# A change to a kernel

A Trainium2 kernel in Tile for eight cores. Each change is traced through the code before it is run; then its result is given, and at the end why.

## The inputs

From the reference program:

~~~python
D_MODEL = 1024
BATCH = 1
SEQ = 1024
DEPTH = 1
HEAD_DIM = 64
DILATIONS = (1, 4, 16)
KEYS_PER_QUERY = 128
WINDOWS = tuple(KEYS_PER_QUERY * d for d in DILATIONS)
N_GROUPS = len(DILATIONS)
HEADS_PER_GROUP = 4
ATT_HEADS = N_GROUPS * HEADS_PER_GROUP
ATT_WIDTH = ATT_HEADS * HEAD_DIM
ATT_OUT_WIDTH = HEADS_PER_GROUP * HEAD_DIM
QUERY_BLOCK = 64
N_BUCKETS = 32
MAX_DISTANCE = WINDOWS[-1]
RWKV_HEADS = D_MODEL // HEAD_DIM
RWKV_WIDTH = RWKV_HEADS * HEAD_DIM
DECAY_LORA = 64
ICLR_LORA = 64
GATE_LORA = 128
RWKV_COLS = 3 * RWKV_WIDTH + DECAY_LORA + ICLR_LORA + GATE_LORA
N_BRANCHES = 2
IN_COLS = 3 * ATT_WIDTH + RWKV_COLS + N_BRANCHES * D_MODEL
D_FF = 4 * D_MODEL
NORM_EPS = 1e-6
LN_X_EPS = 64e-5
L2_EPS = 1e-12
kernel_name = "hybrid_dilated_attn_rwkv7_gated_block"
_drawn_inputs = setup_float32
def setup_float32(seed: int = 0) -> dict:
    key = jax.random.key(0)
    ks = jax.random.split(key, 32)
    L = DEPTH
    nrm = lambda k, shape, scale: jax.random.normal(k, shape, jnp.float32) * scale
    gain = lambda k, shape: 1.0 + 0.05 * jax.random.normal(k, shape, jnp.float32)
    return {
        "x": nrm(ks[0], (BATCH, SEQ, D_MODEL), 1.0),
        "rel_bias": nrm(ks[1], (N_BUCKETS, ATT_HEADS), 0.2),
        "norm_mix_pre": gain(ks[2], (L, D_MODEL)),
        "norm_mix_post": gain(ks[3], (L, D_MODEL)),
        "norm_ffn_pre": gain(ks[4], (L, D_MODEL)),
        "norm_ffn_post": gain(ks[5], (L, D_MODEL)),
        "w_in": nrm(ks[6], (L, D_MODEL, IN_COLS), D_MODEL ** -0.5),
        "b_gate": nrm(ks[7], (L, N_BRANCHES * D_MODEL), 0.02),
        "shift_mu": jax.random.uniform(ks[8], (L, RWKV_COLS), jnp.float32),
        "w0": jax.random.uniform(ks[9], (L, RWKV_WIDTH), jnp.float32, -6.0, 1.0),
        "w_w2": nrm(ks[10], (L, DECAY_LORA, RWKV_WIDTH), 0.1 * DECAY_LORA ** -0.5),
        "a0": nrm(ks[11], (L, RWKV_WIDTH), 0.1),
        "w_a2": nrm(ks[12], (L, ICLR_LORA, RWKV_WIDTH), 0.5 * ICLR_LORA ** -0.5),
        "w_g2": nrm(ks[13], (L, GATE_LORA, RWKV_WIDTH), GATE_LORA ** -0.5),
        "k_k": 0.85 + 0.05 * jax.random.normal(ks[14], (L, RWKV_WIDTH), jnp.float32),
        "k_a": gain(ks[15], (L, RWKV_WIDTH)),
        "r_k": nrm(ks[16], (L, RWKV_HEADS, HEAD_DIM), 0.1),
        "ln_x_w": gain(ks[17], (L, RWKV_WIDTH)),
        "ln_x_b": nrm(ks[18], (L, RWKV_WIDTH), 0.02),
        "w_att_branch": nrm(ks[19], (L, ATT_OUT_WIDTH, D_MODEL), ATT_OUT_WIDTH ** -0.5),
        "w_rwkv_branch": nrm(ks[20], (L, RWKV_WIDTH, D_MODEL), RWKV_WIDTH ** -0.5),
        "w_out": nrm(ks[21], (L, D_MODEL, D_MODEL), D_MODEL ** -0.5),
        "w_ffn1": nrm(ks[22], (L, D_MODEL, D_FF), D_MODEL ** -0.5),
        "w_ffn2": nrm(ks[23], (L, D_FF, D_MODEL), D_FF ** -0.5),
    }
def setup_float32(seed=0):
    import zlib
    import numpy as np
    out = dict(_drawn_inputs(seed))
    spreads = {}
    factors = {'b_gate': 8.0, 'w_w2': 8.0, 'ln_x_b': 4.038}
    for name, (base, spread) in spreads.items():
        noise = np.random.default_rng([zlib.crc32(name.encode()), seed]).standard_normal(out[name].shape)
        drawn = base * np.exp(spread * noise) if base else spread * noise
        out[name] = __import__('jax').numpy.asarray(drawn.astype(out[name].dtype))
    for name, factor in factors.items():
        out[name] = (out[name] * factor).astype(out[name].dtype)
    return out
def setup_inputs():
    return {k: jnp.asarray(v).astype(jnp.bfloat16) for k, v in setup_float32(0).items()}
~~~

## The kernel

This version passes the check below. Parts that the changes do not touch are left out, as marked.

~~~python
import math
import ml_dtypes
import numpy as np
import concourse.bass as bass
from concourse import mybir
BF = mybir.dt.bfloat16
F32 = mybir.dt.float32
ACTF = mybir.ActivationFunctionType
ALU = mybir.AluOpType
AX = mybir.AxisListType
GROUPS = [list(range(8))]
C8 = ("core_a", "core_b", "hbm")
NEG = -1.0e30
DILS = (1, 4, 16)
STARTS = [0, 1, 2, 3, 4, 5, 6, 7, 8, 9, 10, 11, 12, 13, 14, 15, 16, 22, 30, 40, 54, 73, 99,
          134, 182, 246, 332, 450, 609, 825, 1117, 1513]
LVEC = (1280, 384, 384)
def input_shard_spec():
    return {
        "w0": (None, C8),
        "a0": (None, C8),
        "w_w2": (None, None, C8),
# ... lines 23 to 35 left out
    def lvl(b):
        return (((r // (2 * b)) == (c // (2 * b))) & ((r // b) % 2 == 0) & ((c // b) % 2 == 1)).astype(np.float32)
    def lvl_t(b):
        return (((r // (2 * b)) == (c // (2 * b))) & ((r // b) % 2 == 1) & ((c // b) % 2 == 0)).astype(np.float32)
    same = (i[:, None] // 64) == (i[None, :] // 64)
# ... lines 41 to 74 left out
def kernel(tc, ins, outs):
    nc = tc.nc
    pe, act, dve, pool, sp = nc.tensor, nc.scalar, nc.vector, nc.gpsimd, nc.sync
    PS = bass.MemoryType.PSUM
# ... lines 79 to 83 left out
    bias_dram = nc.dram_tensor("bias_vecs", [1, sum(LVEC)], BF)
    from contextlib import ExitStack
    with ExitStack() as ctx:
        cp = ctx.enter_context(tc.tile_pool(name="const", bufs=1))
        wp = ctx.enter_context(tc.tile_pool(name="wbig", bufs=4, side="right"))
        psa = ctx.enter_context(tc.tile_pool(name="psa", bufs=2, space=PS))
        psb = ctx.enter_context(tc.tile_pool(name="psb", bufs=3, space=PS))
        psc = ctx.enter_context(tc.tile_pool(name="psc", bufs=1, space=PS))
        def A():
            return psa.tile([128, 1024], F32, name="pa", tag="pa")
        def B(dt=F32):
            return psb.tile([128, 512] if dt is F32 else [128, 1024], dt, name="pb", tag="pb")
        p2 = ctx.enter_context(ExitStack())
        pp = p2.enter_context(tc.tile_pool(name="rw", bufs=1))
        p1 = ctx.enter_context(ExitStack())
        rp = p1.enter_context(tc.tile_pool(name="prep", bufs=1, side="right"))
        xp = p2.enter_context(tc.tile_pool(name="proj", bufs=1))
        p0 = ExitStack()
        x0 = p0.enter_context(tc.tile_pool(name="xload", bufs=1))
        def coll(*pairs):
            outs_ = [p[0] for p in pairs]
            with tc.collective(replica_groups=GROUPS, shared_outs=outs_, sems=1) as cc:
                (rsem,) = cc.sems
                inc = 0
                for o, i, kw in pairs:
                    inc += cc.remote_dma_broadcast_einops(o, i, remote_sem=rsem, **kw)
                cc.wait_inc(rsem, inc, acquire=outs_)
        warm = cp.tile([128, 128], BF, name="warm")
        pool.memset(warm[:], 0.0)
        mhalf = cp.tile([128, 16], F32, name="mhalf")
        pool.memset(mhalf[:], -0.5)
        pw = cp.tile([128, 1], F32, name="pw")
        pool.memset(pw[:], 1.0)
        pool.tensor_tensor(pw[:], pw[:], mhalf[:, 0:1], ALU.pow)
        wps = psb.tile([128, 512], F32, name="pb", tag="pb")
        for _ in range(40):
            pe.matmul(wps[:, 0:128], warm[:], warm[:], start=True, stop=True)
        lnb10 = cp.tile([128, 1], F32, name="lnb10")
        pool.memset(lnb10[:], 10.0 * math.log(2.0))
        rstm = rp.tile([128, 512], BF, name="rstm")
        pool.memset(rstm[:], 1.0)
        pool.memset(rstm[:].rearrange("p (c t) -> p c t", t=64)[:, :, 0:1], 0.0)
        EL = rp.tile([128, 16, 66], BF, name="EL")
        pool.memset(EL[:, :, 0:1], 1.0)
        NCC = 4 * 128 + 11 * 64 + 8
        cst = cp.tile([128, NCC], BF, name="cst")
        sp.dma_start(out=cst[:, 0:128], in_=c_const[:, 0:128])
        prow1 = cp.tile([8, 128], BF, name="prow1")
        pool.dma_start(out=prow1[:], in_=ins["norm_mix_pre"][0, :].rearrange("(a b) -> a b", a=8))
        xt = [x0.tile([128, 1024], BF, name=f"x{n}") for n in range(8)]
# ... lines 134 to 137 left out
        GC = R0 + 3328
        prow = cp.tile([28, 128], BF, name="prow")
# ... lines 140 to 150 left out
        wl = xp.tile([128, 8, 256], BF, name="wl")
        sp.dma_start(out=wl[:], in_=w_in[0, :, R0 + 3072:R0 + 3328].rearrange("(k p) c -> p k c", p=128))
        sp.dma_start(out=cst[:, 128:], in_=c_const[:, 128:])
        wr = xp.tile([128, 3, 8, 128], BF, name="wr")
        for j in (1, 0, 2):
            sp.dma_start(out=wr[:, j], in_=w_in[0, :, bass.ds(pid * 128 + R0 + j * 1024, 128)].rearrange("(k p) c -> p k c", p=128))
        relb = cp.tile([33, 3], BF, name="relb")
# ... lines 158 to 160 left out
        oh = [x0.tile([33, 1024], BF, name="oh0", tag="oh", bufs=1), x0.tile([33, 1024], BF, name="oh1", tag="oh1", bufs=1)]
# ... lines 162 to 165 left out
        def K(i):
            return cst[:, 512 + i * 64:512 + (i + 1) * 64]
# ... lines 168 to 172 left out
        wlo2 = cp.tile([128, 128], BF, name="wlo2")
        sp.dma_start(out=wlo2[0:64, :], in_=ins["w_w2"][0, :, :])
        sp.dma_start(out=wlo2[64:128, :], in_=ins["w_a2"][0, :, :])
        wg2 = cp.tile([128, 128], BF, name="wg2")
        sp.dma_start(out=wg2[:], in_=ins["w_g2"][0, :, :])
        wg = xp.tile([128, 8, 256], BF, name="wg")
        sp.dma_start(out=wg[:], in_=w_in[0, :, bass.ds(pid * 256 + GC, 256)].rearrange("(k p) c -> p k c", p=128))
        AORD = [(0, 0), (0, 1), (0, 2), (1, 1), (1, 2), (1, 0), (2, 1), (2, 2), (2, 0)]
        wa = xp.tile([128, 8, 576], BF, name="wa")
# ... lines 182 to 184 left out
        lnwb = cp.tile([128, 2, 128], BF, name="lnwb")
# ... lines 186 to 188 left out
        def wtile(pl, src, kk):
            t = pl.tile([128, kk, 4096 // kk], BF, name="wb", tag="wb")
            sp.dma_start(out=t[:], in_=src.rearrange("(k p) c -> p k c", p=128))
            return t
# ... lines 193 to 197 left out
        def wload(pl, n):
            for _ in range(n):
                wts.append(wtile(pl, *wsrc[len(wts)]))
        ssq = cp.tile([128, 9], F32, name="ssq")
        rst = cp.tile([128, 9], F32, name="rst")
        def rsq(dst, src, n, eps):
            pool.tensor_scalar(dst, src, 1.0 / 1024, eps, ALU.mult, ALU.add)
            pool.tensor_tensor(dst, dst, mhalf[:, 0:n], ALU.pow)
        hT = xp.tile([128, 8, 1024], BF, name="hT")
        diag = x0.tile([128, 8, 128], BF, name="diag")
        lnw_ = cp.tile([128, 1], F32, name="lnwarm")
# ... lines 209 to 211 left out
        gmix = cp.tile([128, 8], F32, name="gmix")
        dve.tensor_copy(gmix[:], pt1[:, 0:8])
        for _ in range(44):
# ... lines 215 to 225 left out
        def evac_scaled(i, out, in_, scale_ap):
            if i % 2 == 0:
                act.activation(out, in_, ACTF.Copy, scale=scale_ap)
            else:
                dve.tensor_scalar(out, in_, scale_ap, None, ALU.mult)
# ... lines 231 to 240 left out
        par_t = cp.tile([128, 28], F32, name="par_t")
        dve.tensor_copy(par_t[:], pt[:, 0:28])
        omu = cp.tile([128, 5], F32, name="omu")
        dve.tensor_scalar(omu[:], par_t[:, 0:5], -1.0, 1.0, ALU.mult, ALU.add)
        hb = cp.tile([128, 2], F32, name="hb")
        dve.tensor_scalar(hb[:], par_t[:, 5:7], 0.5, None, ALU.mult)
        hbg = cp.tile([128, 2], F32, name="hbg")
        dve.tensor_scalar(hbg[:], par_t[:, 26:28], 0.5, None, ALU.mult)
        kac = cp.tile([128, 2], F32, name="kac")
# ... lines 250 to 252 left out
        hrk = cp.tile([128, 2], BF, name="hrk")
        dve.tensor_scalar(hrk[:], hind, par_t[:, 9:10], None, ALU.mult)
        HT = [slice(0, 512), slice(512, 1024)]
        def shift(src, mi, out, hf):
            o = out if out.shape[1] == 512 else out[:, HT[hf]]
            f1 = rp.tile([128, 512], BF, name="f1", tag="f1", bufs=3)
            act.activation(f1[:], src[hf], ACTF.Copy, scale=omu[:, mi:mi + 1])
            dve.scalar_tensor_tensor(o[:, 1:512], src[hf][:, 0:511], par_t[:, mi:mi + 1], f1[:, 1:512], ALU.mult, ALU.add)
            if hf == 0:
                pool.tensor_copy(o[:, 0:1], f1[:, 0:1])
            else:
                dve.scalar_tensor_tensor(o[:, 0:1], src[0][:, 511:512], par_t[:, mi:mi + 1], f1[:, 0:1], ALU.mult, ALU.add)
        def proj(w):
            ts = [A()[:, 0:512], B()[:]]
            for nf in range(2):
                for k in range(8):
                    pe.matmul(ts[nf], w[:, k], hT[:, k, HT[nf]], start=(k == 0), stop=(k == 7))
            return ts
        def T2(name):
            return rp.tile([128, 1024], BF, name=name)
        def tmp(name, dt=BF):
            return rp.tile([128, 512] if dt is BF else [128, 1024], dt, name=name, tag="tmp" if dt is BF else "tmpf", bufs=11 if dt is BF else 3)
        kx, vx = T2("kx"), T2("vx")
        hs = range(2)
        AR = pp.tile([128, 8, 2, 128], BF, name="AR")
        EmL, ta, btl, ktl, rk, sg = T2("EmL"), T2("ta"), T2("btl"), T2("ktl"), T2("rk"), T2("sg")
        eLC = pp.tile([128, 16], F32, name="eLC")
# ... lines 280 to 290 left out
        for hf in hs:
            ss = psc.tile([128, 512], F32, name="pc", tag="pc")
# ... lines 293 to 301 left out
        for i, parts in enumerate((((0, 0, 512), (0, 512, 512)), ((0, 0, 256), (1, 256, 256), (1, 512, 128), (2, 640, 384)))):
            bvec = x0.tile([1, 1024], BF, name="bvec", tag="bvec", bufs=2)
            for nf in range(2):
                ps = psc.tile([128, 512], F32, name="pc", tag="pc")
# ... lines 306 to 328 left out
        for hf in hs:
# ... lines 330 to 339 left out
            def ar(i):
                return AR[:, bs, i, :].rearrange("p b (c t) -> p b c t", t=64)
            def b3(ap):
                return ap.rearrange("p (b c t) -> p b c t", c=2, t=64)
            def el(off):
                return EL[:].rearrange("p (b c) t -> p b c t", c=2)[:, bs, :, off:off + 64]
# ... lines 346 to 354 left out
        v1 = rp.tile([128, 1024], BF, name="v1")
# ... lines 356 to 358 left out
        lsend = rp.tile([128, 128], BF, name="lsend")
        p0.close()
        p3 = p2.enter_context(tc.tile_pool(name="units", bufs=1))
        bt12 = {}
        def bt0_load(r, a):
            t = pp.tile([128, 640], BF, name="bt0", tag="bt0", bufs=4)
            n0 = 512 + 128 * a
            sp.dma_start(out=t[:, 0:n0], in_=bass.AP(bias_dram, 131 - 128 * a - 2 * r, [[4, 128], [1, n0]]))
            return t
        for a in range(2):
            n1 = 128 + 128 * a
            t = pp.tile([128, 2, n1], BF, name=f"bt12_{a}")
# ... lines 371 to 375 left out
        def hown(k):
            return hT[:, k, :].rearrange("p (i r q) -> p r i q", r=2, q=2)[:, :, :, bass.ds(par, 1)]
        def attn_proj(c0, m, scale, name):
            ps = A()
            for k in range(8):
                pe.matmul(ps[0:m, 0:512].rearrange("p (r i) -> p r i", r=2), wa[:, k, c0:c0 + m], hown(k)[:, :, :, 0], start=(k == 0), stop=(k == 7))
            ts = []
            for i, sc in enumerate(scale):
                t = pp.tile([64, 512], BF, name=f"{name}{i}")
                act.activation(t[:], ps[64 * i:64 * i + 64, 0:512], ACTF.Copy, scale=sc)
                ts.append(t)
            return ts
        q0, q1 = attn_proj(0, 128, (0.125, 0.125), "t1")
        q2, k1 = attn_proj(128, 128, (0.125, 1.0), "t2")
        def U(name):
            return p3.tile([128, 16, 64], BF, name=name, tag="u", bufs=14)
        def K4(name, shape, dt=BF):
            return p3.tile(shape, dt, name=name, tag="k4", bufs=4)
        H = [slice(0, 64), slice(64, 128)]
        def m2(mask2, n):
            return mask2.rearrange("p (a c) -> p a c", a=1).broadcast_to([128, n, mask2.shape[1]])
        def uv(t, h):
            return t[:].rearrange("p (b h) c -> p b h c", h=2)[:, :, h, :]
        def v3(ap, n):
            return ap.rearrange("p (b c) -> p b c", b=n)
        btl_b = lambda b: btl[:, b * 128:(b + 1) * 128]
        ktl_b = lambda b: ktl[:, b * 128:(b + 1) * 128]
        QB = [range(0, 4), range(4, 8)]
        QS = [slice(0, 4), slice(4, 8)]
        QU = [slice(0, 8), slice(8, 16)]
        Nm, T_, TT_, RB = U("Nm"), U("T_"), U("TT_"), U("RB")
        Bt = K4("Bt", [128, 16, 128])
        KR = K4("KR", [128, 16, 2, 64])
        vt, be, ke = U("vt"), U("be"), U("ke")
        flq = lambda tl, q: tl[:, QU[q], :].rearrange("p b c -> p (b c)")
        for q in range(2):
# ... lines 412 to 418 left out
            psn = [B(), psc.tile([128, 512], F32, name="pc", tag="pc")]
# ... lines 420 to 430 left out
        def premask(lv):
            t = U("NL")
            for q in range(2):
                (dve if lv == 2 else pool).tensor_tensor(t[:, QU[q]], Nm[:, QU[q]], m2(m_lvl[lv], 8), ALU.mult)
            return t
        NLn = premask(2)
        ps = B()
# ... lines 438 to 440 left out
        lrec = rp.tile([128, 8, 128], BF, name="lrec")
        AG = dict(repeat="R p f -> S p R f")
        coll((lrec[:], lsend[:], AG))
        lr1 = [lrec[:, 0:4].rearrange("p r f -> p (r f)"), lrec[:, 4:8].rearrange("p r f -> p (r f)")]
        v12 = pp.tile([128, 4, 128], BF, name="v12")
        v0 = pp.tile([128, 8, 64], BF, name="v0")
        k0 = pp.tile([64, 1024], BF, name="k0")
        k2_ = pp.tile([64, 512], BF, name="k2_")
        def vproj():
            ps = A()
            for nf in range(2):
                for k in range(8):
                    pe.matmul(ps[:, HT[nf]], wa[:, k, 256:384], hT[:, k, HT[nf]], start=(k == 0), stop=(k == 7))
            act.activation(k0[:], ps[64:128, :], ACTF.Copy)
            act.activation(k2_[:].rearrange("p (r i) -> p r i", r=2), ps[0:64, :].rearrange("p (i r q) -> p r i q", r=2, q=2)[:, :, :, bass.ds(par, 1)][:, :, :, 0], ACTF.Copy)
            yield
            ps = A()
            for r in range(2):
                for a in range(2):
                    for k in range(8):
                        j = r * 2 + a
                        pe.matmul(ps[:, j * 128:(j + 1) * 128], hown(k)[:, r, a * 128:(a + 1) * 128, 0], wa[:, k, 384:512], start=(k == 0), stop=(k == 7))
            act.activation(v12[:].rearrange("p a b -> p (a b)"), ps[:, 0:512], ACTF.Copy)
            yield
            for n in range(8):
                for k in range(8):
                    pe.matmul(ps[:, 512 + n * 64:512 + (n + 1) * 64], hT[:, k, n * 128:(n + 1) * 128], wa[:, k, 512:576], start=(k == 0), stop=(k == 7))
            act.activation(v0[:].rearrange("p a b -> p (a b)"), ps[:, 512:1024], ACTF.Copy)
            yield
        oT = pp.tile([64, 8, 2, 32], BF, name="oT")
        def att_tile(r, a):
# ... lines 472 to 493 left out
            mx = pp.tile([128, 4], F32, name="mx", tag="mx", bufs=2)
            P = pp.tile([128, 1152], BF, name="P", tag="P", bufs=1)
            sm = pp.tile([128, 4], F32, name="sm", tag="sm", bufs=2)
# ... lines 497 to 511 left out
            PT = pp.tile([128, 9, 128], BF, name="PT", tag="PT", bufs=1)
            pt_ = psa.tile([128, 2048], BF, name="pt", tag="pa")
# ... lines 514 to 532 left out
        gsend = pp.tile([128, 8, 2, 128], BF, name="gsend")
        def gate(j):
            ps = A()
            for nf in range(2):
                for k in range(8):
                    pe.matmul(ps[:, HT[nf]], wg[:, k, j * 128:(j + 1) * 128], hT[:, k, HT[nf]], start=(k == 0), stop=(k == 7))
                    if k == 7:
                        act.activation(gsend[:, nf * 4:nf * 4 + 4, j, :], ps[:, HT[nf]].rearrange("p (s f) -> p s f", s=4), ACTF.Tanh, scale=0.5, bias=hbg[:, j:j + 1])
                    yield
        for hf in hs:
            lo = 1 - hf
            pool.tensor_tensor(v1[:, hf * 512 + lo:hf * 512 + 512], v1[:, hf * 512 + lo:hf * 512 + 512], vraw[:, hf * 512 + lo - 1:hf * 512 + 511], ALU.add)
        def side_work(q):
            psn = [B(), B()]
            for b in QB[q]:
                for h in range(2):
                    for c in range(2):
                        pe.matmul(psn[h][H[c], (b % 4) * 128:(b % 4 + 1) * 128], ktl_b(b)[H[h], H[c]], AR[H[h], b, :, H[c]], start=True, stop=True, skip_group_check=True)
            for h in range(2):
                act.activation(KR[:].rearrange("p (b h) a c -> p b h (a c)", h=2)[:, QS[q], h, :], v3(psn[h][:], 4), ACTF.Copy)
            pool.tensor_tensor(KR[:, QU[q], 0, :], KR[:, QU[q], 0, :], m2(m_upneg, 8), ALU.mult)
            pool.tensor_tensor(KR[:, QU[q], 1, :], KR[:, QU[q], 1, :], m2(m_upinc, 8), ALU.mult)
            pool.tensor_tensor(RB[:, QU[q]], RB[:, QU[q]], m2(m_upinc, 8), ALU.mult)
            yield
            for src, dst in ((lambda b: vx[:, b * 128:(b + 1) * 128], vt), (lambda b: AR[:, b, 0, :], None), (btl_b, be), (ktl_b, ke)):
                ps = B(BF)
                for j, b in enumerate(QB[q]):
                    pe.transpose(ps[:, j * 128:(j + 1) * 128], src(b), ident)
                if dst is None:
                    act.activation(Bt[:, QU[q], 0:64], ps[:, 0:512].rearrange("p (u i) -> p u i", i=64), ACTF.Copy, scale=-1.0)
                else:
                    act.activation(flq(dst, q), ps[:, 0:512], ACTF.Copy)
                yield
            ps = B()
            for j in range(8):
                u = q * 8 + j
                for c in range(2):
                    pe.matmul(ps[H[c], j * 64:(j + 1) * 64], KR[H[c], u, 0, :], vt[H[c], u, :], start=True, stop=True, skip_group_check=True)
            act.activation(Bt[:, QU[q], 64:128], v3(ps[:], 8), ACTF.Copy)
            yield
        def both(*gens):
            gens = list(gens)
            while gens:
                for g in list(gens):
                    try:
                        next(g)
                        yield
                    except StopIteration:
                        gens.remove(g)
        def serial(*gens):
            for g in gens:
                yield from g
        def fill(g, n=1):
            for _ in range(n):
                next(g, None)
        back = both(serial(side_work(0), side_work(1)), serial(vproj(), att_tile(0, 0), att_tile(1, 0), att_tile(0, 1)))
        last = att_tile(1, 1)
        gates = serial(gate(0), gate(1))
        for lv in (2, 4, 8, 16, 32):
            NL = NLn
            NLn = premask(2 * lv) if lv < 32 else None
            G = U("G")
            Tn = U("Tn") if lv < 32 else None
            TTn = U("TTn")
            for q in range(2):
                ps = B()
                for j in range(8):
                    u = q * 8 + j
                    for c in range(2):
                        pe.matmul(ps[H[c], j * 64:(j + 1) * 64], NL[H[c], u, :], TT_[H[c], u, :], start=True, stop=True, skip_group_check=True)
                act.activation(flq(G, q), ps[:], ACTF.Copy)
            fill(back, 2)
            for q in range(2):
                ps = B()
                for j in range(8):
                    u = q * 8 + j
                    for c in range(2):
                        pe.matmul(ps[H[c], j * 64:(j + 1) * 64], T_[H[c], u, :], G[H[c], u, :], start=True, stop=True, skip_group_check=True)
                dve.tensor_tensor(flq(TTn, q), ps[:], flq(TT_, q), ALU.add)
                if Tn is not None:
# ... lines 613 to 624 left out
            T_, TT_ = Tn, TTn
            if lv == 16:
# ... lines 627 to 633 left out
                bon = p3.tile([128, 16], F32, name="bon")
# ... lines 635 to 639 left out
                for hf in range(2):
                    gps = B()
                    for j in range(4):
                        b = hf * 4 + j
                        pe.matmul(gps[:, j * 128:(j + 1) * 128], sg[:, b * 128:(b + 1) * 128], wg2[:], start=True, stop=True)
                    act.activation(r8(gt)[:, QS[hf], :], v3(gps[:], 4), ACTF.Copy)
                pool.tensor_tensor(pre[:], pre[:], gt[:], ALU.mult)
                pool.tensor_tensor(r8(lg), r8(gt), m2(lnw, 8), ALU.mult)
        p1.close()
        wpb = ctx.enter_context(tc.tile_pool(name="wbigb", bufs=5, side="right"))
        watt = wpb.tile([64, 4, 1024], BF, name="watt", tag="wb")
        sp.dma_start(out=watt[:], in_=ins["w_att_branch"][0, :, :].rearrange("(h p) c -> p h c", p=64))
        wload(wpb, 4)
        x_own = wpb.tile([128, 1024], BF, name="x_own", bufs=1)
        act.dma_start(out=x_own[:], in_=ins["x"][0, bass.ds(pid * 128, 128), :])
        gpost = wpb.tile([128, 2, 1024], BF, name="gpost", bufs=1)
        act.dma_start(out=gpost[:, 0], in_=ins["norm_mix_post"][0:1, :].broadcast_to([128, 1024]))
        act.dma_start(out=gpost[:, 1], in_=ins["norm_ffn_post"][0:1, :].broadcast_to([128, 1024]))
        fill(back, 99)
        PQ = K4("PQ", [128, 16, 128])
        Ms = U("Ms")
        De = K4("De", [128, 16, 64], F32)
        S = U("S")
        pool.memset(S[:, 0, :], 0.0)
        Rp = p3.tile([128, 8, 128], BF, name="Rp", tag="u", bufs=14)
        yi = K4("yi", [128, 8, 2, 64], F32)
        for q in range(2):
            for r in range(2):
                ps = B()
                for j in range(4):
                    u = q * 8 + r * 4 + j
                    for c in range(2):
                        pe.matmul(ps[H[c], j * 128:(j + 1) * 128], TT_[H[c], u, :], Bt[H[c], u, :], start=True, stop=True, skip_group_check=True)
                o = PQ[:, q * 8 + r * 4:q * 8 + r * 4 + 4, :].rearrange("p b c -> p (b c)")
                if r == 0:
                    act.activation(o, ps[:], ACTF.Copy)
                else:
                    dve.tensor_copy(o, ps[:])
            psm = [B(), B()]
            for b in QB[q]:
                col = slice((b % 4) * 64, (b % 4) * 64 + 64)
                for h in range(2):
                    for c in range(2):
                        pe.matmul(psm[c][H[h], col], PQ[H[c], 2 * b + h, 0:64], be[H[c], 2 * b + h, :], start=True, stop=True, skip_group_check=True)
            for c in range(2):
                act.activation(Ms[:].rearrange("p (b c) j -> p b c j", c=2)[:, QS[q], c, :], v3(psm[c][:, 0:256], 4), ACTF.Copy)
            psd = [B(), B()]
            for b in QB[q]:
                col = slice((b % 4) * 64, (b % 4) * 64 + 64)
                for h in range(2):
                    for c in range(2):
                        pe.matmul(psd[c][H[h], col], be[H[c], 2 * b + h, :], PQ[H[c], 2 * b + h, 64:128], start=True, stop=False, skip_group_check=True)
                    for c in range(2):
                        pe.matmul(psd[c][H[h], col], ke[H[c], 2 * b + h, :], vt[H[c], 2 * b + h, :], start=False, stop=True, skip_group_check=True)
            for c in range(2):
                e = eLC[:].rearrange("p (b c) -> p b c", c=2)[:, QS[q], c:c + 1].broadcast_to([128, 4, 64])
                dve.tensor_tensor(De[:].rearrange("p (b c) i -> p b c i", c=2)[:, QS[q], c, :], v3(psd[c][:, 0:256], 4), e, ALU.mult)
        def ry(q):
            psr = [B(), B()]
            for b in QB[q]:
                col = slice((b % 4) * 64, (b % 4) * 64 + 64)
                for h in range(2):
                    for c in range(2):
                        pe.matmul(psr[c][H[h], col], PQ[H[c], 2 * b + h, 0:64], RB[H[c], 2 * b + h, :], start=True, stop=True, skip_group_check=True)
            for c in range(2):
                dve.tensor_tensor(Rp[:, QS[q], H[c]], v3(psr[c][:, 0:256], 4), AR[:, QS[q], 1, H[c]], ALU.add)
            psy = [B(), B()]
            for b in QB[q]:
                col = slice((b % 4) * 64, (b % 4) * 64 + 64)
                for h in range(2):
                    u = 2 * b + h
                    for c in range(2):
                        pe.matmul(psy[h][H[c], col], RB[H[c], u, :], PQ[H[c], u, 64:128], start=True, stop=False, skip_group_check=True)
                    for c in range(2):
                        pe.matmul(psy[h][H[c], col], KR[H[c], u, 1, :], vt[H[c], u, :], start=False, stop=True, skip_group_check=True)
            for h in range(2):
                act.activation(yi[:, QS[q], h, :], v3(psy[h][:, 0:256], 4), ACTF.Copy)
        st = p3.tile([128, 16, 6], F32, name="st")
        mv = p3.tile([128, 16, 2], F32, name="mv")
        rr = p3.tile([128, 16], F32, name="rr")
        yn, orw = U("yn"), U("orw")
        nmr = p3.tile([128, 16], F32, name="nmr")
        def post_a(b0, b1):
            us = slice(2 * b0, 2 * b1)
            nb_ = b1 - b0
            psy = [B(), B()]
            for b in range(b0, b1):
                for h in range(2):
                    for c in range(2):
                        pe.matmul(psy[h][H[c], (b - b0) * 64:(b - b0 + 1) * 64], Rp[H[h], b, H[c]], S[H[h], 2 * b + c, :], start=True, stop=True, skip_group_check=True)
            for h in range(2):
                dve.tensor_tensor(yi[:, b0:b1, h, :], yi[:, b0:b1, h, :], v3(psy[h][:, 0:nb_ * 64], nb_), ALU.add)
            for b in range(b0, b1):
                for h in range(2):
                    u = b * 2 + h
                    dve.bn_stats(st[:, u, :], yi[:, b, h, :])
                    dve.bn_aggr(mv[:, u, :], st[:, u, :])
            pool.tensor_scalar(rr[:, us], mv[:, us, 1], 1.0, 64e-5, ALU.mult, ALU.add)
            pool.tensor_tensor(rr[:, us], rr[:, us], mhalf[:, 0:2 * nb_], ALU.pow)
        def post_b(b0, b1):
            us = slice(2 * b0, 2 * b1)
            dve.scalar_tensor_tensor(nmr[:, us], mv[:, us, 0], -1.0, rr[:, us], ALU.mult, ALU.mult)
            for b in range(b0, b1):
                for h in range(2):
                    u = b * 2 + h
                    if h == 0:
                        dve.tensor_scalar(yn[:, u, :], yi[:, b, h, :], mv[:, u, 0:1], rr[:, u:u + 1], ALU.subtract, ALU.mult)
                    else:
                        act.activation(yn[:, u, :], yi[:, b, h, :], ACTF.Identity, scale=rr[:, u:u + 1], bias=nmr[:, u:u + 1])
            dve.tensor_tensor(yn[:, us, :], yn[:, us, :], lg[:, us, :], ALU.mult)
            dve.tensor_tensor(orw[:, us, :], yn[:, us, :], pre[:, us, :], ALU.add)
        cps = psc.tile([128, 8, 64], F32, name="pc", tag="pc")
        dve.tensor_copy(S[:, 1, :], De[:, 0, :])
        for c in range(1, 15):
            ps = cps[:, c % 8, :]
            for h in range(2):
                pe.matmul(ps[H[h]], Ms[H[h], c, :], S[H[h], c, :], start=True, stop=True, skip_group_check=True)
            dve.scalar_tensor_tensor(De[:, c, :], S[:, c, :], eLC[:, c:c + 1], De[:, c, :], ALU.mult, ALU.add)
            if c % 2 == 0:
                fill(last)
            else:
                fill(gates)
            dve.scalar_tensor_tensor(S[:, c + 1, :], ps, eLC[:, c:c + 1], De[:, c, :], ALU.mult, ALU.add)
            if c in (2, 4):
                ry(c // 2 - 1)
            for f, at, b0, b1 in ((post_a, 7, 0, 4), (post_b, 10, 0, 4), (post_a, 10, 4, 6), (post_b, 13, 4, 6), (post_a, 12, 6, 7),
                                  (post_b, 14, 6, 7), (post_a, 14, 7, 8), (post_b, 14, 7, 8)):
                if at == c:
                    f(b0, b1)
        fill(last, 9)
        oall = cp.tile([64, 8, 64], BF, name="oall")
        A2A = dict(rearrange="R p S f -> S p R f")
        coll((oall[:], oT[:].rearrange("p s r i -> p s (r i)"), A2A))
        rall = cp.tile([128, 8, 128], BF, name="rall")
        coll((rall[:], orw[:].rearrange("p (b h) i -> p b (h i)", h=2), A2A))
        fill(gates, 99)
        thg = cp.tile([128, 16, 128], BF, name="thg")
        coll((thg[:].rearrange("p (r j) f -> p r (j f)", j=2), gsend[:].rearrange("p s j f -> p s (j f)"), A2A))
        att_n = cp.tile([64, 4, 128], BF, name="att_n")
        for h in range(4):
            act.activation(att_n[:, h, :].rearrange("k (i r p) -> k p r i", r=2, p=2),
                             oall[:, 2 * h:2 * h + 2, :].rearrange("k p (r i) -> k p r i", r=2), ACTF.Copy)
        m0 = thg[:, 0:8]
        pa = A()
        for m in range(8):
            for h in range(4):
                pe.matmul(pa[:, m * 128:(m + 1) * 128], watt[:, h, m * 128:(m + 1) * 128], att_n[:, h, :], start=(h == 0), stop=(h == 3))
        fl2 = lambda ap: ap.rearrange("p a b -> p (a b)")
        dve.scalar_tensor_tensor(fl2(m0), fl2(thg[:, 0:8]), 1.0, pa[:], ALU.add, ALU.mult)
        p2.close()
        wp2 = ctx.enter_context(tc.tile_pool(name="wbig2", bufs=11, side="right"))
# ... lines 791 to 793 left out
        tp = ctx.enter_context(tc.tile_pool(name="tail", bufs=1))
        rT = tp.tile([128, 8, 128], BF, name="rT")
# ... lines 796 to 803 left out
        mT = tp.tile([128, 8, 128], BF, name="mT")
        for m4 in range(4):
# ... lines 806 to 811 left out
            m1 = tp.tile([128, 256], BF, name="m1", tag="m1", bufs=2)
# ... lines 813 to 818 left out
        tst = tp.tile([128, 16], F32, name="tst")
        jk = fl2(rT[:])
        def col(i):
            return tst[:, i:i + 1]
        pog = tp.tile([128, 1024], BF, name="pog")
        def sq_and_gain(ps, g, out, i):
            for nf in range(2):
                act.activation(jk[:, HT[nf]], ps[:, HT[nf]], ACTF.Square, accum_out=col(i + nf))
                dve.tensor_tensor(out[:, HT[1 - nf]], ps[:, HT[1 - nf]], gpost[:, g, HT[1 - nf]], ALU.mult)
            dve.tensor_tensor(col(i), col(i), col(i + 1), ALU.add)
# ... lines 829 to 831 left out
        dg2 = tp.tile([128, 128], BF, name="dg2")
        dve.tensor_scalar(dg2[:], ident, col(2), 0.5, ALU.mult, ALU.mult)
        h2T = tp.tile([128, 8, 128], BF, name="h2T")
        for k4 in range(2):
# ... lines 836 to 846 left out
        x1 = tp.tile([128, 1024], F32, name="x1")
# ... lines 848 to 854 left out
        hff = tp.tile([128, 32, 128], BF, name="hff")
        for j in range(8):
# ... lines 857 to 860 left out
            rl = tp.tile([128, 512], BF, name="rl", tag="rl", bufs=2)
# ... lines 862 to 867 left out
        pfg = tp.tile([128, 1024], F32, name="pfg")
# ... lines 869 to 873 left out
        for nf in range(2):
            dve.scalar_tensor_tensor(res[:, nf], pfg[:, HT[nf]], col(11), x1[:, HT[nf]], ALU.mult, ALU.add)
            every = wp.tile([128, 8, 512], BF, name="every", tag="wb")
# ... lines 877 to 880 left out
~~~

## The check

Each version is built for the chip and then run in the instruction-level simulator with its race detector on. The run must end, and the outputs must be finite and agree with the reference within bounds. A version can fail by a data race, a semaphore race, a deadlock, NaN or inf, wrong values, a read of memory that it has not written, or a refusal by the build. The simulator fills memory that was never written with NaN and refuses most reads of bytes that still belong to an earlier tile. Tile gives a tile its slot at its first write; tiles of one tag take their slots in the order in which the code first writes them, while other ready work may be reordered; a deadlock over slots is found when the kernel is built.

## Change 1, to the kernel above

~~~diff
--- before.py
+++ after.py
@@ -585,8 +585,7 @@
         def fill(g, n=1):
             for _ in range(n):
                 next(g, None)
-        back = both(serial(side_work(0), side_work(1)), serial(vproj(), att_tile(0, 0), att_tile(1, 0), att_tile(0, 1)))
-        last = att_tile(1, 1)
+        back = both(serial(side_work(0), side_work(1)), serial(vproj(), att_tile(0, 0), att_tile(1, 0), att_tile(0, 1), att_tile(1, 1)))
         gates = serial(gate(0), gate(1))
         for lv in (2, 4, 8, 16, 32):
             NL = NLn
@@ -662,111 +661,147 @@
         S = U("S")
         pool.memset(S[:, 0, :], 0.0)
         Rp = p3.tile([128, 8, 128], BF, name="Rp", tag="u", bufs=14)
-        yi = K4("yi", [128, 8, 2, 64], F32)
-        for q in range(2):
-            for r in range(2):
-                ps = B()
-                for j in range(4):
-                    u = q * 8 + r * 4 + j
-                    for c in range(2):
-                        pe.matmul(ps[H[c], j * 128:(j + 1) * 128], TT_[H[c], u, :], Bt[H[c], u, :], start=True, stop=True, skip_group_check=True)
-                o = PQ[:, q * 8 + r * 4:q * 8 + r * 4 + 4, :].rearrange("p b c -> p (b c)")
-                if r == 0:
-                    act.activation(o, ps[:], ACTF.Copy)
-                else:
-                    dve.tensor_copy(o, ps[:])
-            psm = [B(), B()]
-            for b in QB[q]:
-                col = slice((b % 4) * 64, (b % 4) * 64 + 64)
-                for h in range(2):
-                    for c in range(2):
-                        pe.matmul(psm[c][H[h], col], PQ[H[c], 2 * b + h, 0:64], be[H[c], 2 * b + h, :], start=True, stop=True, skip_group_check=True)
-            for c in range(2):
-                act.activation(Ms[:].rearrange("p (b c) j -> p b c j", c=2)[:, QS[q], c, :], v3(psm[c][:, 0:256], 4), ACTF.Copy)
-            psd = [B(), B()]
-            for b in QB[q]:
-                col = slice((b % 4) * 64, (b % 4) * 64 + 64)
-                for h in range(2):
-                    for c in range(2):
-                        pe.matmul(psd[c][H[h], col], be[H[c], 2 * b + h, :], PQ[H[c], 2 * b + h, 64:128], start=True, stop=False, skip_group_check=True)
-                    for c in range(2):
-                        pe.matmul(psd[c][H[h], col], ke[H[c], 2 * b + h, :], vt[H[c], 2 * b + h, :], start=False, stop=True, skip_group_check=True)
-            for c in range(2):
-                e = eLC[:].rearrange("p (b c) -> p b c", c=2)[:, QS[q], c:c + 1].broadcast_to([128, 4, 64])
-                dve.tensor_tensor(De[:].rearrange("p (b c) i -> p b c i", c=2)[:, QS[q], c, :], v3(psd[c][:, 0:256], 4), e, ALU.mult)
-        def ry(q):
-            psr = [B(), B()]
-            for b in QB[q]:
-                col = slice((b % 4) * 64, (b % 4) * 64 + 64)
-                for h in range(2):
-                    for c in range(2):
-                        pe.matmul(psr[c][H[h], col], PQ[H[c], 2 * b + h, 0:64], RB[H[c], 2 * b + h, :], start=True, stop=True, skip_group_check=True)
-            for c in range(2):
-                dve.tensor_tensor(Rp[:, QS[q], H[c]], v3(psr[c][:, 0:256], 4), AR[:, QS[q], 1, H[c]], ALU.add)
-            psy = [B(), B()]
-            for b in QB[q]:
-                col = slice((b % 4) * 64, (b % 4) * 64 + 64)
+        orw, yn = U("orw"), U("yn")
+        st = p3.tile([128, 16, 6], F32, name="st")
+        mv = p3.tile([128, 16, 2], F32, name="mv")
+        rr = p3.tile([128, 16], F32, name="rr")
+        nmr = p3.tile([128, 16], F32, name="nmr")
+        ysb = {}
+        quad = {}
+        def cb(ap):
+            return ap.rearrange("p (b c) j -> p c b j", c=2)
+        def pq_mm(i):
+            quad[i] = B()
+            for j in range(4):
+                u = i * 4 + j
+                for c in range(2):
+                    pe.matmul(quad[i][H[c], j * 128:(j + 1) * 128], TT_[H[c], u, :], Bt[H[c], u, :], start=True, stop=True, skip_group_check=True)
+        def pq_evac(i):
+            o = PQ[:, i * 4:i * 4 + 4, :].rearrange("p b c -> p (b c)")
+            if i == 0:
+                act.activation(o[:, 0:256], quad[i][:, 0:256], ACTF.Copy)
+                dve.tensor_copy(o[:, 256:512], quad[i][:, 256:512])
+            else:
+                act.activation(o, quad[i][:], ACTF.Copy)
+        def qv(i, k):
+            return quad[i][:].rearrange("p (c k b j) -> p k c b j", c=2, k=4, b=2)[:, k]
+        def qs(i, k, c, b):
+            o = c * 512 + k * 128 + (b % 2) * 64
+            return quad[i][:, o:o + 64]
+        def md_mm(i):
+            quad[i] = A()
+            for b in (2 * i, 2 * i + 1):
                 for h in range(2):
                     u = 2 * b + h
                     for c in range(2):
-                        pe.matmul(psy[h][H[c], col], RB[H[c], u, :], PQ[H[c], u, 64:128], start=True, stop=False, skip_group_check=True)
+                        pe.matmul(qs(i, 0, c, b)[H[h]], PQ[H[c], u, 0:64], be[H[c], u, :], start=True, stop=True, skip_group_check=True)
+            for b in (2 * i, 2 * i + 1):
+                for h in range(2):
+                    u = 2 * b + h
                     for c in range(2):
-                        pe.matmul(psy[h][H[c], col], KR[H[c], u, 1, :], vt[H[c], u, :], start=False, stop=True, skip_group_check=True)
+                        pe.matmul(qs(i, 1, c, b)[H[h]], be[H[c], u, :], PQ[H[c], u, 64:128], start=True, stop=False, skip_group_check=True)
+                    for c in range(2):
+                        pe.matmul(qs(i, 1, c, b)[H[h]], ke[H[c], u, :], vt[H[c], u, :], start=False, stop=True, skip_group_check=True)
+        def md_evac(i):
+            cs = slice(4 * i, 4 * i + 4)
+            act.activation(cb(Ms[:, cs]), qv(i, 0), ACTF.Copy)
+            dve.tensor_tensor(cb(De[:, cs]), qv(i, 1), cb(eLC[:, cs].rearrange("p (c o) -> p c o", o=1)).broadcast_to([128, 2, 2, 64]), ALU.mult)
+        def r_mm(i):
+            for b in (2 * i, 2 * i + 1):
+                for h in range(2):
+                    u = 2 * b + h
+                    for c in range(2):
+                        pe.matmul(qs(i, 2, c, b)[H[h]], PQ[H[c], u, 0:64], RB[H[c], u, :], start=True, stop=True, skip_group_check=True)
+        def r_evac(i):
+            bs = slice(2 * i, 2 * i + 2)
+            v = lambda ap: ap.rearrange("p b (c t) -> p c b t", c=2)
+            dve.tensor_tensor(v(Rp[:, bs, :]), qv(i, 2), v(AR[:, bs, 1, :]), ALU.add)
+        yis = {}
+        def y_mm(b):
+            if b == 0:
+                ysb[0], ysb[1] = B(), B()
+            col = slice(b * 64, b * 64 + 64)
             for h in range(2):
-                act.activation(yi[:, QS[q], h, :], v3(psy[h][:, 0:256], 4), ACTF.Copy)
-        st = p3.tile([128, 16, 6], F32, name="st")
-        mv = p3.tile([128, 16, 2], F32, name="mv")
-        rr = p3.tile([128, 16], F32, name="rr")
-        yn, orw = U("yn"), U("orw")
-        nmr = p3.tile([128, 16], F32, name="nmr")
-        def post_a(b0, b1):
-            us = slice(2 * b0, 2 * b1)
-            nb_ = b1 - b0
-            psy = [B(), B()]
-            for b in range(b0, b1):
+                u = 2 * b + h
+                for c in range(2):
+                    pe.matmul(ysb[h][H[c], col], RB[H[c], u, :], PQ[H[c], u, 64:128], start=True, stop=False, skip_group_check=True)
+                for c in range(2):
+                    pe.matmul(ysb[h][H[c], col], KR[H[c], u, 1, :], vt[H[c], u, :], start=False, stop=True, skip_group_check=True)
+        def y_evac(i):
+            yis[i] = pp.tile([128, 2, 2, 64], F32, name="yi", tag="bt0", bufs=4)
+            for h in range(2):
+                act.activation(yis[i][:, :, h, :], v3(ysb[h][:, i * 128:i * 128 + 128], 2), ACTF.Copy)
+        def yv(u):
+            return yis[u // 4][:, u // 2 % 2, u % 2, :]
+        def post_mm(b):
+            if b == 0:
+                ysb[2] = A()
+            for h in range(2):
+                for c in range(2):
+                    o = h * 512 + b * 64
+                    pe.matmul(ysb[2][H[c], o:o + 64], Rp[H[h], b, H[c]], S[H[h], 2 * b + c, :], start=True, stop=True, skip_group_check=True)
+        def y_add(b0, b1):
+            v = yis[b0 // 2][:, b0 % 2:b0 % 2 + b1 - b0].rearrange("p b h i -> p h b i")
+            dve.tensor_tensor(v, v, ysb[2][:].rearrange("p (h b i) -> p h b i", h=2, i=64)[:, :, b0:b1], ALU.add)
+        micro = []
+        def pop(n):
+            for _ in range(min(n, len(micro))):
+                micro.pop(0)()
+        def post(b0, b1, late):
+            u0, u1 = 2 * b0, 2 * b1
+            us = slice(u0, u1)
+            micro.append(lambda: y_add(b0, b1))
+            for u in range(u0, u1):
+                micro.append(lambda u=u: dve.bn_stats(st[:, u, :], yv(u)))
+                micro.append(lambda u=u: dve.bn_aggr(mv[:, u, :], st[:, u, :]))
+            def scale():
+                pool.tensor_scalar(rr[:, us], mv[:, us, 1], 1.0, 64e-5, ALU.mult, ALU.add)
+                pool.tensor_tensor(rr[:, us], rr[:, us], mhalf[:, 0:u1 - u0], ALU.pow)
+                if not late:
+                    pool.tensor_scalar(nmr[:, us], mv[:, us, 0], -1.0, None, ALU.mult)
+                    pool.tensor_tensor(nmr[:, us], nmr[:, us], rr[:, us], ALU.mult)
+                    for u in range(u0, u1):
+                        act.activation(yn[:, u, :], yv(u), ACTF.Identity, scale=rr[:, u:u + 1], bias=nmr[:, u:u + 1])
+                    pool.tensor_tensor(yn[:, us, :], yn[:, us, :], lg[:, us, :], ALU.mult)
+                    pool.tensor_tensor(orw[:, us, :], yn[:, us, :], pre[:, us, :], ALU.add)
+            micro.append(scale)
+            if late:
+                for u in range(u0, u1):
+                    micro.append(lambda u=u: dve.scalar_tensor_tensor(yn[:, u, :], yv(u), mv[:, u, 0:1], lg[:, u, :], ALU.subtract, ALU.mult))
+                for u in range(u0, u1):
+                    micro.append(lambda u=u: dve.scalar_tensor_tensor(orw[:, u, :], yn[:, u, :], rr[:, u:u + 1], pre[:, u, :], ALU.mult, ALU.add))
+        EN = mybir.EngineType
+        with tc.manual_schedule(engines={EN.PE, EN.DVE, EN.Activation}):
+            pq_mm(0)
+            pq_evac(0)
+            md_mm(0)
+            md_evac(0)
+            cps = psc.tile([128, 8, 64], F32, name="pc", tag="pc")
+            dve.tensor_copy(S[:, 1, :], De[:, 0, :])
+            pe_work = {1: (lambda: r_mm(0), lambda: pq_mm(1)), 2: (lambda: md_mm(1),), 3: (lambda: r_mm(1), lambda: y_mm(0)),
+                       4: (lambda: y_mm(1), lambda: pq_mm(2)), 5: (lambda: post_mm(0), lambda: post_mm(1)),
+                       6: (lambda: md_mm(2),), 7: (lambda: r_mm(2), lambda: y_mm(2)), 8: (lambda: y_mm(3), lambda: pq_mm(3)),
+                       9: (lambda: post_mm(2), lambda: post_mm(3)), 10: (lambda: md_mm(3),),
+                       11: (lambda: r_mm(3), lambda: y_mm(4)), 12: (lambda: y_mm(5), lambda: post_mm(4), lambda: post_mm(5)),
+                       13: (lambda: y_mm(6), lambda: y_mm(7)), 14: (lambda: post_mm(6),)}
+            evac = {1: (lambda: r_evac(0), lambda: pq_evac(1)), 2: (lambda: md_evac(1),), 3: (lambda: r_evac(1),),
+                    4: (lambda: pq_evac(2),), 5: (lambda: y_evac(0), lambda: post(0, 2, False)), 6: (lambda: md_evac(2),), 7: (lambda: r_evac(2),),
+                    8: (lambda: pq_evac(3),), 9: (lambda: y_evac(1), lambda: post(2, 4, False)), 10: (lambda: md_evac(3),), 11: (lambda: r_evac(3),),
+                    12: (lambda: y_evac(2), lambda: post(4, 6, True)), 13: (lambda: y_evac(3),), 14: (lambda: post(6, 7, True),)}
+            for c in range(1, 15):
+                ps = cps[:, c % 8, :]
                 for h in range(2):
-                    for c in range(2):
-                        pe.matmul(psy[h][H[c], (b - b0) * 64:(b - b0 + 1) * 64], Rp[H[h], b, H[c]], S[H[h], 2 * b + c, :], start=True, stop=True, skip_group_check=True)
-            for h in range(2):
-                dve.tensor_tensor(yi[:, b0:b1, h, :], yi[:, b0:b1, h, :], v3(psy[h][:, 0:nb_ * 64], nb_), ALU.add)
-            for b in range(b0, b1):
-                for h in range(2):
-                    u = b * 2 + h
-                    dve.bn_stats(st[:, u, :], yi[:, b, h, :])
-                    dve.bn_aggr(mv[:, u, :], st[:, u, :])
-            pool.tensor_scalar(rr[:, us], mv[:, us, 1], 1.0, 64e-5, ALU.mult, ALU.add)
-            pool.tensor_tensor(rr[:, us], rr[:, us], mhalf[:, 0:2 * nb_], ALU.pow)
-        def post_b(b0, b1):
-            us = slice(2 * b0, 2 * b1)
-            dve.scalar_tensor_tensor(nmr[:, us], mv[:, us, 0], -1.0, rr[:, us], ALU.mult, ALU.mult)
-            for b in range(b0, b1):
-                for h in range(2):
-                    u = b * 2 + h
-                    if h == 0:
-                        dve.tensor_scalar(yn[:, u, :], yi[:, b, h, :], mv[:, u, 0:1], rr[:, u:u + 1], ALU.subtract, ALU.mult)
-                    else:
-                        act.activation(yn[:, u, :], yi[:, b, h, :], ACTF.Identity, scale=rr[:, u:u + 1], bias=nmr[:, u:u + 1])
-            dve.tensor_tensor(yn[:, us, :], yn[:, us, :], lg[:, us, :], ALU.mult)
-            dve.tensor_tensor(orw[:, us, :], yn[:, us, :], pre[:, us, :], ALU.add)
-        cps = psc.tile([128, 8, 64], F32, name="pc", tag="pc")
-        dve.tensor_copy(S[:, 1, :], De[:, 0, :])
-        for c in range(1, 15):
-            ps = cps[:, c % 8, :]
-            for h in range(2):
-                pe.matmul(ps[H[h]], Ms[H[h], c, :], S[H[h], c, :], start=True, stop=True, skip_group_check=True)
-            dve.scalar_tensor_tensor(De[:, c, :], S[:, c, :], eLC[:, c:c + 1], De[:, c, :], ALU.mult, ALU.add)
-            if c % 2 == 0:
-                fill(last)
-            else:
-                fill(gates)
-            dve.scalar_tensor_tensor(S[:, c + 1, :], ps, eLC[:, c:c + 1], De[:, c, :], ALU.mult, ALU.add)
-            if c in (2, 4):
-                ry(c // 2 - 1)
-            for f, at, b0, b1 in ((post_a, 7, 0, 4), (post_b, 10, 0, 4), (post_a, 10, 4, 6), (post_b, 13, 4, 6), (post_a, 12, 6, 7),
-                                  (post_b, 14, 6, 7), (post_a, 14, 7, 8), (post_b, 14, 7, 8)):
-                if at == c:
-                    f(b0, b1)
-        fill(last, 9)
+                    pe.matmul(ps[H[h]], Ms[H[h], c, :], S[H[h], c, :], start=True, stop=True, skip_group_check=True)
+                dve.scalar_tensor_tensor(De[:, c, :], S[:, c, :], eLC[:, c:c + 1], De[:, c, :], ALU.mult, ALU.add)
+                for f in pe_work[c]:
+                    f()
+                dve.scalar_tensor_tensor(S[:, c + 1, :], ps, eLC[:, c:c + 1], De[:, c, :], ALU.mult, ALU.add)
+                for f in evac.get(c, ()):
+                    f()
+                pop(3 if c < 14 else 0)
+            post_mm(7)
+            post(7, 8, True)
+            pop(99)
         oall = cp.tile([64, 8, 64], BF, name="oall")
         A2A = dict(rearrange="R p S f -> S p R f")
         coll((oall[:], oT[:].rearrange("p s r i -> p s (r i)"), A2A))
~~~

### Trace

1. Diff in order.
   - `back` gains `att_tile(1, 1)`; `last` goes.
   - `yi` leaves tag `k4` for four `yis` tiles of tag `bt0` in `pp`.
   - `orw, yn` swap declaration order (tag `u`).
   - The two-half loop over q becomes quads of four u: `pq_mm` (tag `pb`), and `md_mm`/`r_mm` sharing one `A()` (tag `pa`, two banks).
   - `y_mm` uses two `B()` for all b; `post_mm` uses one `A()` for all b.
   - `post` queues closures in `micro`.
   - The block runs under `tc.manual_schedule` for PE, DVE and Activation.
   - `fill(last)` and `fill(gates)` leave the loop; `fill(gates, 99)` stays.

2. Is `att_tile(1, 1)` finished before `oT` is sent? `fill(back, 99)` runs ahead of the block. `side_work` yields 6 times per q, so 12; `vproj` yields 3. The removed calls were 7 `fill(last)` plus `fill(last, 9)`, enough for a tile of at most 16 steps. On that measure back needs at most 15 + 64 = 79 steps, under 99. The body of `att_tile` is partly left out. Nothing printed still names `last`.

3. Do the new names get values before use? `quad[i]` is a `B()` from `pq_mm(i)`, then an `A()` from `md_mm(i)`. For i=0: pq, pq_evac, md, md_evac before the loop, r_mm and r_evac at c=1. For i=1: pq at 1, md at 2, r at 3. For i=2: 4, 6, 7. For i=3: 8, 10, 11. Each `pq_evac(i)` comes before its rebind and each `r_evac(i)` after `r_mm(i)`, so the views match the 1024-column tile.

4. Chain operands. `md_evac(i)` writes Ms and De at indices 4i..4i+3. The chain meets index 1 after md_evac(0), 4 after the evacuation at c=2, 8 after c=6, 12 after c=10, and 14 is within the last group. `S[:, 1, :]` is copied from `De[:, 0, :]` after md_evac(0). No read runs ahead of its writer.

5. Index layout. `qs` places (c,k,b) at c*512 + k*128 + (b%2)*64. `qv` splits 1024 as c=2, k=4, b=2, j=64 and yields p c b j. `cb(Ms[:, cs])` also gives p c b j with index 2b+c. For i=1, b=3, c=1 the column is 512+64 and the target is local 2*1+1=3, that is index 7 = 2*3+1. eLC becomes [128,2,2,1], broadcast to 64: the factor of the same index. Rp's view `p b (c t) -> p c b t` agrees with the old `H[c]` slices.

6. PSUM accumulation. Can a `start=True` break an open group? In `md_mm`, for each (b,h), the two starts go to bank c=0 and bank c=1, then the two accumulations follow at the same places. No other start reaches those banks between them, and the k=0 products are finished. The Trainium skill's PSUM page says `first_mm` clears bits over the whole bank on the written quadrants, not data. So later `r_mm` or `y_mm` starts leave finished columns readable. In `y_mm(b)`, the starts for c=0 and c=1 share bank h but sit on partitions 0–63 and 64–127, different quadrants, and both accumulations come before the next b. Groups are intact.

7. Row tiles. `md_mm` and `r_mm` take row half H[c] and write bank c: different row tiles go to different banks. `post_mm` takes H[h] and writes bank h. `pq_mm`, `y_mm` and the chain write one bank from both row halves, but the output halves differ, so the quadrants differ. The skill's PSUM page measures the TensorE collision on one bank × quadrant, which is not formed.

8. ACT and DVE on one bank: `pq_evac(0)` splits one bank between `act.activation(o[:, 0:256]...` and `dve.tensor_copy(o[:, 256:512]...`, and `md_evac` reads k=0 on ACT and k=1 on DVE in the same banks. Reads colliding would be an error by that page. Both accesses are to a single tile, and same-bank accesses of two engines within a tensor are ordered by the framework's bank tracker when dependencies are recorded. A fixed issue order supplies no dependency of its own, but nothing printed removes the tracker. These pairs are ordered, and so are `y_evac` against later `y_mm` and `y_add` against later `post_mm`.

9. Slots of `pa`, two. quad0 and quad1 take both. `ysb[2]` at c=5 needs one: quad0's last read is `r_evac(0)` at c=1. quad2 at c=6 takes quad1's slot (last read c=3). quad3 at c=10 takes quad2's (last read c=7), while `ysb[2]` keeps its own to the end. Strict rotation would give quad3 the slot of `ysb[2]`; slots come from a free pool, so the free one is taken.

10. Slots of `pb`, three. quad0, quad1, then `ysb[0]`, `ysb[1]` at c=3 when both quads have been evacuated; quad2 at c=4 takes the third, evacuated at c=4; quad3 at c=8 takes it again. Every needed release precedes its first write in code order, so the fixed engine order makes no cycle.

11. Tag `bt0`, four slots of 1280 bytes; `yi` is 4*64*4 = 1024 bytes. Its old tiles are read by attention, exhausted by `fill(back, 99)`. Four `yis` fill at most four slots. The `bt0_load` calls are left out.

12. Tag `u`, 14 slots. At yn and orw, the live tiles are RB, vt, be, ke, TT_, Ms, S, Rp, yn and orw, ten, plus lg and pre if they share the tag: twelve. Their declarations are left out. First writes run S, Ms, Rp, yn, orw. Does TT_ held until c=8 exhaust it? Not at twelve.

13. The output side. `y_evac(0)` at c=5 follows y_mm(0), y_mm(1) (c=3, 4); y_evac(1) at 9 follows 7, 8; y_evac(2) at 12 follows 11, 12; y_evac(3) at 13 follows y_mm(6), y_mm(7). `post_mm(0)`, `post_mm(1)` at c=5 read S 0..3 with S up to 5 written. At c=9, S 4..7 with 9 written. At c=12, S 8..11 with 12 written. At 14, S 12, 13; after the loop, S 14, 15. Rp for b=6, 7 exists since c=11.

14. `micro` order. post(0,2) queues 1+8+1 = 10, drained 3,3,3,1 at c=5..8. post(2,4) drains 3,3,3 at c=9..11, its `scale` at 12, then two of post(4,6)'s 18, leaving 16; three more go at 13. At 14 nothing pops, and `pop(99)` takes 13+10+10 = 33. Loop closures bind `u=u`; b0 and us belong to each call. `y_add(6,7)` uses `yis[3][:, 0:1]`, `y_add(7,8)` uses `[:, 1:2]`. All 16 u reach orw.

15. Algebra and operands. Late: (y−mean)*lg, then *rr + pre, equal to the old form. Early: y*rr − mean*rr, *lg, + pre. Each DVE instruction has at most one PSUM input (qv with eLC or AR, `ysb[2]` with yis), and Pool touches only SBUF. The [2,2,64] views have three free dimensions, which the 3-D layout of tensor_tensor holds.

16. The riskiest new access is quad3's `A()` beside the long-lived `ysb[2]`, closed by `r_evac(2)` at c=7 ahead of `md_mm(3)` at c=10. Remaining doubt lies in left-out lines and in the scheduling context itself. No fault follows from the printed lines; the forecast is a pass.

Verdict before the run: it passes the check (chance of passing: 77 in 100).

### Result

The version passed the check.

## Why change 1 passed

A near version deadlocked:

~~~text
concourse.bass_interp.DeadlockException: Deadlock detected!
Tile wb_2377 (needed by I-2378, InstDMACopy from kernel.py::191) is waiting for a slot of tag 'wb' (without tag= or offset=, a tile's tag is its name) of pool 'wbigb' (bufs=5); all of that tag's slots are held by watt_1730, wb_1732, wb_1734, wb_1736, wb_1738.
Tile yi_1824 (needed by I-1979, InstActivation from kernel.py::732) is waiting for a slot of tag 'k4' of pool 'units' (bufs=4); all of that tag's slots are held by Bt_701, De_1814, KR_702, PQ_1812.
If the tiles on a line above must be live at the same time, raise bufs= for their tag or give some of them another tag.
[cut]
~~~

From that version to this one:

~~~diff
--- before.py
+++ after.py
@@ -717,5 +717,5 @@
             v = lambda ap: ap.rearrange("p b (c t) -> p c b t", c=2)
             dve.tensor_tensor(v(Rp[:, bs, :]), qv(i, 2), v(AR[:, bs, 1, :]), ALU.add)
-        yi = K4("yi", [128, 8, 2, 64], F32)
+        yis = {}
         def y_mm(b):
             if b == 0:
@@ -729,8 +729,9 @@
                     pe.matmul(ysb[h][H[c], col], KR[H[c], u, 1, :], vt[H[c], u, :], start=False, stop=True, skip_group_check=True)
         def y_evac(i):
+            yis[i] = pp.tile([128, 2, 2, 64], F32, name="yi", tag="bt0", bufs=4)
             for h in range(2):
-                act.activation(yi[:, 2 * i:2 * i + 2, h, :], v3(ysb[h][:, i * 128:i * 128 + 128], 2), ACTF.Copy)
+                act.activation(yis[i][:, :, h, :], v3(ysb[h][:, i * 128:i * 128 + 128], 2), ACTF.Copy)
         def yv(u):
-            return yi[:, u // 2, u % 2, :]
+            return yis[u // 4][:, u // 2 % 2, u % 2, :]
         def post_mm(b):
             if b == 0:
@@ -741,5 +742,5 @@
                     pe.matmul(ysb[2][H[c], o:o + 64], Rp[H[h], b, H[c]], S[H[h], 2 * b + c, :], start=True, stop=True, skip_group_check=True)
         def y_add(b0, b1):
-            v = yi[:, b0:b1].rearrange("p b h i -> p h b i")
+            v = yis[b0 // 2][:, b0 % 2:b0 % 2 + b1 - b0].rearrange("p b h i -> p h b i")
             dve.tensor_tensor(v, v, ysb[2][:].rearrange("p (h b i) -> p h b i", h=2, i=64)[:, :, b0:b1], ALU.add)
         micro = []
~~~

Tag `k4` has four slots. `Bt`, `KR`, `PQ` and `De` fill them, so a fifth tile needs one released.

In the near version `yi` was that fifth tile, first written by `y_evac(0)` at c=5. The earliest release is `Bt`, whose last reader is `pq_mm(3)` at c=8. `KR` and `PQ` are read until c=13, `De` until c=14. PE, DVE and Activation are in `tc.manual_schedule`, so Activation likely cannot take `md_evac(2)` (c=6) ahead of the blocked `y_evac(0)`. The chain's c=8 matmul reads `Ms` index 8, which `md_evac(2)` writes, and it stands before `pq_mm(3)` on PE: a cycle.

The message names `yi_1824`, `I-1979` and those four holders. The `wb` line is likely a consequence: `watt` is read only after the block.

Here `yis[i] = pp.tile([128, 2, 2, 64], F32, name="yi", tag="bt0", bufs=4)` gives four 1024-byte tiles slots of 1280 bytes. The earlier `bt0` tiles are most likely read by the attention tiles, whose lines are left out; `fill(back, 99)` issues what is left of those, `att_tile(1, 1)` included, before the block.

The original kernel could keep `yi` in `k4`: all `PQ` matmuls, the last readers of `Bt`, preceded `ry`. The rule comes from the message and from Tile's slots at first write. No program was built for the near version, so nothing reached a chip.

The trace in hindsight. The forecast was right. Step 11 decided it: the `bt0` slots, sized 1280 against 1024 bytes, are free after `fill(back, 99)`. The recount agrees: 79 steps against 99, queue sizes 10, 10, 18, 10 and 10, and 33 left for `pop(99)`. The gap is one of depth: step 1 noted that `yi` leaves `k4`, but no step counted that tag's four holders, and step 16 named quad3 on tag `pa` as the riskiest access, while the run of the near version points to `yi`. Steps 2, 11 and 12 leaned on left-out lines (`att_tile`, `bt0_load` calls, the `lg` and `pre` declarations). The result settles their slot doubts and those about `tc.manual_schedule` for the build and the simulator only.

To carry over. When a change fixes the issue order of engines and interleaves formerly separate phases, recount each tag: for every tile first written inside the block, find the last access, read or write, to the holder of a slot it can take and check that this access does not stand behind that write.
